# A change to a kernel

A Trainium2 kernel in raw Bass. Each change is traced through the code before it is run; then its result is given, and at the end why.

## The inputs

From the reference program:

~~~python
D_MODEL = 2048
BATCH = 1
SEQ = 512
DEPTH = 2
CHUNK = 64
HEAD_DIM = 64
D_MIX = D_MODEL
A_HEADS = (D_MIX // 2) // HEAD_DIM
A_WIDTH = A_HEADS * HEAD_DIM
A_LEFT_CHUNKS = 8
A_BAND = (A_LEFT_CHUNKS + 1) * CHUNK
MAX_REL_DIST = 128
B_HEADS = (D_MIX - A_WIDTH) // HEAD_DIM
B_WIDTH = B_HEADS * HEAD_DIM
B_KV_HEADS = max(1, B_HEADS // 8)
B_KV_WIDTH = B_KV_HEADS * HEAD_DIM
B_WINDOW = 128
B_BAND_CHUNKS = max(1, B_WINDOW // CHUNK)
B_BAND = B_BAND_CHUNKS * CHUNK
ROPE_THETA = 10000.0
EPS = 1e-6
NEG = -1e30
COL_SIZES = [A_WIDTH, A_WIDTH, A_WIDTH, A_WIDTH, B_WIDTH, B_KV_WIDTH, B_KV_WIDTH, B_WIDTH]
D_IN = sum(COL_SIZES)
SPLITS = [int(v) for v in np.cumsum(COL_SIZES)[:-1]]
kernel_name = "hybrid_chunked_relbias_swa_sink_gated"
_drawn_inputs = setup_inputs
def setup_inputs(seed: int = 0) -> dict:
    key = jax.random.key(seed)
    ks = jax.random.split(key, 8)
    x = jax.random.normal(ks[0], (BATCH, SEQ, D_MODEL), jnp.float32)
    norm_g = 1.0 + 0.02 * jax.random.normal(ks[1], (DEPTH, D_MODEL), jnp.float32)
    w_in = jax.random.normal(ks[2], (DEPTH, D_MODEL, D_IN), jnp.float32) * (D_MODEL ** -0.5)
    a_rel_bias = 0.1 * jax.random.normal(ks[3], (DEPTH, A_HEADS, 2 * MAX_REL_DIST + 1), jnp.float32)
    b_sinks = 0.5 * jax.random.normal(ks[4], (DEPTH, B_HEADS), jnp.float32)
    w_out = jax.random.normal(ks[5], (DEPTH, D_MIX, D_MODEL), jnp.float32) * (D_MIX ** -0.5)
    final_norm_g = 1.0 + 0.02 * jax.random.normal(ks[6], (D_MODEL,), jnp.float32)
    return {"x": x, "norm_g": norm_g, "w_in": w_in, "a_rel_bias": a_rel_bias,
            "b_sinks": b_sinks, "w_out": w_out, "final_norm_g": final_norm_g}
def setup_inputs(seed=0):
    import zlib
    import numpy as np
    out = dict(_drawn_inputs(seed))
    spreads = {}
    factors = {'norm_g': 8.0, 'a_rel_bias': 8.0, 'b_sinks': 8.0, 'final_norm_g': 2.79}
    for name, (base, spread) in spreads.items():
        noise = np.random.default_rng([zlib.crc32(name.encode()), seed]).standard_normal(out[name].shape)
        drawn = base * np.exp(spread * noise) if base else spread * noise
        out[name] = __import__('jax').numpy.asarray(drawn.astype(out[name].dtype))
    for name, factor in factors.items():
        out[name] = (out[name] * factor).astype(out[name].dtype)
    return out
~~~

## The kernel

This version passes the check below. Parts that the changes do not touch are left out, as marked.

~~~python
from contextlib import ExitStack
import numpy as np
import concourse.bass as bass
from concourse import mybir
F32 = mybir.dt.float32
F32R = mybir.dt.float32r
ALU = mybir.AluOpType
ACT = mybir.ActivationFunctionType
P = 128
SEQ = 512
D_MODEL = 2048
DEPTH = 2
# ... lines 13 to 20 left out
SCALE = HEAD_DIM ** -0.5
NEG = -1e30
LOWEST = 3.0e38
KT = D_MODEL // P
QT = SEQ // P
PAIRS = A_WIDTH // P
PTS = 4
KC = KT // PTS
A_SLOTS = 4 * PAIRS
IN_TILES = (4 * A_WIDTH + 2 * B_WIDTH + 2 * KV_WIDTH) // P
OUT_TILES = D_MODEL // P
TILES = IN_TILES + OUT_TILES
W_PAD = 2
E_A = 8
E_B = 4
# ... lines 36 to 41 stand in the diff
X_DMAS = 8
POOL_OUT = [2, 5, 8, 11, 14]
VECTOR_OUT = [k for k in range(KT) if k not in POOL_OUT]
EXT = 640
# ... lines 46 to 48 left out
N_CONST = 5
def trunk(nc, xT, w, rb, sinks, gains, cos, sin, eye, flip, ext, xs, out):
    with ExitStack() as ctx:
        def sb(name, shape, dt=F32):
            return ctx.enter_context(nc.sbuf_tensor(name, shape, dt))
        def bank(name):
            return ctx.enter_context(nc.psum_tensor(name, [P, SEQ], F32))
        def sem(name):
            return ctx.enter_context(nc.semaphore(name))
        act_hi = sb("act_hi", [P, KT, SEQ], F32R)
        act_lo = sb("act_lo", [P, KT, SEQ], F32R)
        xy = sb("xy", [P, KT, SEQ])
# ... lines 61 to 63 left out
        strips = sb("strips", [P, 2, SEQ])
        q_st = sb("q_st", [P, 2, SEQ], F32R)
        k_hi2 = sb("k_hi2", [P, 2, SEQ], F32R)
        k_lo2 = sb("k_lo2", [P, 2, SEQ], F32R)
        v_st = sb("v_st", [P, 1536], F32R)
# ... lines 69 to 75 stand in the diff
        eye_sb = sb("eye_sb", [P, P])
        flip_sb = sb("flip_sb", [P, P])
        ones_sb = sb("ones_sb", [P, P])
        mask_b = sb("mask_b", [P, 192])
        gain_sb = sb("gain_sb", [P, (DEPTH + 1) * KT])
        nsink = sb("nsink", [P, DEPTH * 2 * PAIRS])
        psink = sb("psink", [P, DEPTH * 2 * PAIRS])
        psink_now = sb("psink_now", [P, 2])
        nsink_now = sb("nsink_now", [P, 2])
        eps_sb = sb("eps_sb", [P, 1])
        nmax = sb("nmax", [P, 2, 2])
        psum_e = sb("psum_e", [P, 2, 2])
# ... lines 88 to 94 stand in the diff
        acc = [t_graw, t_gate]
        ext_sb = temp[0:2 * PAIRS * DEPTH, 0:2, :].rearrange("p a b -> p (a b)")[:, 0:EXT]
        a_v = v_st[:, 0:1024].rearrange("p (t c) -> p t c", t=QT)
        b_v = v_st[:, :].rearrange("p (g t c) -> p g t c", g=2, t=QT)
# ... lines 99 to 102 left out
        const_in = sem("const_in")
# ... lines 104 to 110 left out
        x_ready = sem("x_ready")
        x_stored = sem("x_stored")
        h_hi_done = sem("h_hi_done")
        h_lo_done = sem("h_lo_done")
# ... lines 115 to 120 stand in the diff
        sq_even_done = sem("sq_even_done")
        nsink_set = sem("nsink_set")
        acc_done = [sem("acc_done0"), sem("acc_done1")]
        ms_done = sem("ms_done")
# ... lines 125 to 133 left out
        rope_cos = sem("rope_cos")
        rope_done = sem("rope_done")
# ... lines 136 to 151 left out
        y_done = sem("y_done")
        y_hi_done = sem("y_hi_done")
        y_lo_done = [sem("y_lo_done0"), sem("y_lo_done1")]
        res_in = [sem("res_in0"), sem("res_in1")]
# ... lines 156 to 165 left out
        def tile0(L):
            return L * TILES
        def pair_a(L, a):
            return L * (2 * PAIRS) + a
        def pair_b(L, b):
            return L * (2 * PAIRS) + b + PAIRS
# ... lines 172 to 177 left out
        def att_a(L, a):
            return "a", pair_a(L, a), L * V_LAYER + a, step_a(L, a), 0
        def att_b(L, b, kv):
            return "b", pair_b(L, b), L * V_LAYER + PAIRS, step_b(L, b), kv
        def xy_tile(j):
            if isinstance(j, int):
                return xy[:, j, :]
            return xy[:, bass.ds(j, 1), :].rearrange("p o s -> p (o s)")
# ... lines 186 to 196 left out
        def carry_wait(eng):
            eng.sem_inc(carried, 1)
        @block.sync
        def _(sp):
            def prefetch(T, s):
                sp.wait_ge(w_lo_done, T * PTS + (s + 1) * PTS)
                sp.dma_start(w_raw[:, s % 2, :], w_v[bass.ds(T * P + (s + 2) * P, P), :]).then_inc(w_in[s % 2], 16)
            def load_strips(L, a):
                pair = ext[bass.ds((L * PAIRS + a) * 2, 2), :]
                top = bass.AP(tensor=pair.tensor, offset=pair.offset, ap=[[1, 64], [EXT, 2], [1, SEQ]])
                end = bass.AP(tensor=pair.tensor, offset=pair.offset + 64, ap=[[1, 64], [EXT, 2], [1, SEQ - CHUNK]])
                sp.dma_start(strips[0:64, :, :], top).then_inc(strips_in, 16)
                sp.dma_start(strips[64:P, :, 0:SEQ - CHUNK], end).then_inc(strips_in, 16)
# ... lines 210 to 219 stand in the diff
            for c in range(X_DMAS):
                sp.dma_start(xy[:, c * n:(c + 1) * n, :], xT_v[:, c * n:(c + 1) * n, :]).then_inc(x_in[c], 16)
            sp.dma_start(w_raw[:, 1, :], w[1]).then_inc(w_in[1], 16)
            sp.dma_start(ext_sb[:, EXT - REL:EXT], rb).then_inc(rb_in, 16)
            sink_rows = bass.AP(tensor=sinks.tensor, offset=sinks.offset, ap=[[0, P], [1, DEPTH * 2 * PAIRS]])
            sp.dma_start(psink[:, :], sink_rows).then_inc(const_in, 16)
            for dst, src in ((cos_sb, cos), (sin_sb, sin), (eye_sb, eye), (flip_sb, flip)):
                sp.dma_start(dst[:, :], src).then_inc(const_in, 16)
# ... lines 228 to 237 stand in the diff
                with sp.Fori(1, PAIRS) as u:
                    for s in range(4):
                        prefetch(T + u * 4, s)
                    load_strips(L, u)
# ... lines 242 to 246 left out
                sp.wait_ge(q_done, pair_b(L, PAIRS))
                sp.wait_ge(x_stored, L * (16 * OUT_TILES) + 16)
                for s in range(2):
                    load_residual(L, s, s)
                for s in range(2):
# ... lines 252 to 259 stand in the diff
            for k in range(KT):
                if k in POOL_OUT:
                    sp.wait_ge(out_made[1], POOL_OUT.index(k) + 1)
                else:
# ... lines 264 to 270 stand in the diff
                wh = w_hi[:, n % 2, k * P:(k + 1) * P]
                wl = w_lo[:, n % 2, k * P:(k + 1) * P]
# ... lines 273 to 279 stand in the diff
                    if ready is not None:
                        ready(k)
                    last = k == KT - 1
# ... lines 283 to 288 stand in the diff
                pe.wait_ge(proj_free, v)
                for t in range(QT):
                    mm = pe.transpose(ps_o[0][:, t * P:(t + 1) * P], t_v[:, t * P:(t + 1) * P], eye_sb[:, :])
                mm.then_inc(v_turned, 1)
# ... lines 293 to 304 left out
            def turn_a(e0, e):
# ... lines 306 to 309 left out
                for kt in range(i + 1):
                    mm = pe.transpose(ps_t[e % 2][:, kt * P:(kt + 1) * P], probs[:, e % 2, kt * P:(kt + 1) * P],
                                      flip_sb[:, :])
                mm.then_inc(turned, 1)
            def values_a(v, e0, h):
# ... lines 315 to 317 left out
                for kt in range(QT):
                    for part in (pt_hi, pt_lo):
                        mm = pe.matmul(ps_o[h][:, kt * P:SEQ], a_v[:, kt, h * P:(h + 1) * P],
                                       part[:, kt * (PT_STEP + P):kt * PT_STEP + SEQ],
                                       start=(kt == 0 and part is pt_hi), stop=(kt == QT - 1 and part is pt_lo))
                mm.then_inc(o_done, 1)
            def scores_b(g, v, e0, e, kv):
# ... lines 325 to 330 left out
                for i in (2 * j, 2 * j + 1):
# ... lines 332 to 336 left out
                    mm = pe.matmul(dst, qs, k_lo2[:, kv, keys], start=False, stop=True)
                mm.then_inc(s_done, 1)
            def turn_b(e0, e):
                j = e % 2
                pe.wait_ge(normed, e0 + (e + 1))
                if e >= 2:
                    pe.wait_ge(pt_done, e0 + (e - 1))
                c = 0
                for i in (2 * j, 2 * j + 1):
                    for half in range(2):
                        if i == 0 and half == 0:
                            continue
                        src = (i % 2) * 256 + half * P
                        mm = pe.transpose(ps_t[e % 2][:, c:c + P], probs[:, e % 2, src:src + P], eye_sb[:, :])
                        c += P
                mm.then_inc(turned, 1)
            def values_b(v, e0, h, kv):
# ... lines 354 to 356 left out
                for kt in range(QT):
                    n = min(256, SEQ - kt * P)
                    for part in (pt_hi, pt_lo):
                        mm = pe.matmul(ps_o[h][:, kt * P:kt * P + n], b_v[:, kv, kt, h * 64:h * 64 + P],
                                       part[:, h * PT_B + kt * 256:h * PT_B + kt * 256 + n], start=(kt == 0 and part is pt_hi),
                                       stop=(kt == QT - 1 and part is pt_lo), skip_group_check=True)
                mm.then_inc(o_done, 1)
            def attend(att, p):
                if att is None:
                    return
                kind, g, v, e0, kv = att
                if kind == "a":
                    if p in PV_A:
                        values_a(v, e0, PV_A.index(p))
                    if 2 <= p < 2 + E_A:
                        turn_a(e0, p - 2)
# ... lines 373 to 382 stand in the diff
                for s in range(slots):
                    wait_bank(T, s)
                    for pt in range(PTS):
                        p = s * PTS + pt
# ... lines 387 to 401 stand in the diff
                    if s == 3:
                        wait_bank(T, s)
                    for pt in range(PTS):
                        project(T, s, pt, ready=(lambda k: pe.wait_ge(h_lo_done, L * KT + (k + 1))) if s == 0 else None,
# ... lines 406 to 411 stand in the diff
                unit(T + (A_SLOTS + 4), 2, att_b(L, 0, 0), True)
                with pe.Fori(2, PAIRS // 2 + 1) as u:
                    unit(T + (u * 2 + (A_SLOTS + 2)), 2, att_b(L, u - 1, 0), False)
                with pe.Fori(PAIRS // 2 + 1, PAIRS) as u:
                    unit(T + (u * 2 + (A_SLOTS + 2)), 2, att_b(L, u - 1, 1), False)
                O = T + IN_TILES
# ... lines 418 to 420 left out
                wait_bank(O, 0)
                for pt in range(PTS):
                    attend(last_att, pt)
                    for k in range(pt % 2 * 8, min(pt % 2 * 8 + 8, KT - 1)):
                        dst, wh, wl = ps_proj[0][:, :], w_hi[:, 0, k * P:(k + 1) * P], w_lo[:, 0, k * P:(k + 1) * P]
                        if pt < 2:
                            if k % KC == 0:
                                pe.wait_ge(w_lo_done, O * PTS + (k // KC + 1))
# ... lines 429 to 431 left out
                        else:
                            y_ready(k)
                            mm = pe.matmul(dst, wh, act_lo[:, k, :], start=False, stop=False)
                mm.then_inc(part_done, 1)
                wait_bank(O, 1)
                for pt in range(PTS):
                    attend(last_att, PTS + pt)
                    project(O, 1, pt, ks=[k for k in range(pt * KC, (pt + 1) * KC) if k < KT - 1])
                for s in range(2):
                    project(O, s, PTS - 1, ks=[KT - 1], ready=y_ready if s == 0 else None)
                with pe.Fori(1, OUT_TILES // 2) as o:
# ... lines 443 to 449 stand in the diff
            def copy(dst, src, scale=1.0):
                return nc.scalar.activation(dst, src, ACT.Copy, scale=scale)
            def split_w(T, s, c, part=None):
# ... lines 453 to 456 left out
                if c == (0 if part is None else PTS - 1):
                    act.wait_ge(proj_done, T + s)
# ... lines 459 to 463 left out
            def hi_v_b(v):
                act.wait_ge(v_turned, v + 1)
                for kv in range(2):
                    src = ps_o[0][:, :].rearrange("p (t r c) -> p t r c", t=QT, c=64)[:, :, kv, :]
                    copy(b_v[:, kv, :, 0:64], src)
                    last = copy(b_v[:, kv, :, 128:192], src)
                last.then_inc(v_hi_done, 1)
            def hi_q(src_ready, g, reverse):
                src_ready()
                for h in range(2):
                    rows = slice(64 * h, 64 * h + 64)
                    dst = q_st[rows, h, :].rearrange("p (t c) -> p t c", t=QT)
                    src = t_q[rows, :].rearrange("p (t c) -> p t c", t=QT)
                    last = copy(dst, src[:, :, ::-1] if reverse else src, scale=SCALE)
                last.then_inc(q_hi_done, 1)
            def hi_k(src_ready):
                src_ready()
                for h in range(2):
                    for half in range(2):
                        last = copy(k_hi2[64 * half:64 * half + 64, h, :], t_k[64 * h:64 * h + 64, :])
                last.then_inc(k_hi_done, 1)
            def swap(T, s, src):
                act.wait_ge(proj_free, T + (s + 1))
                for r in range(4):
                    last = copy(t_sw[32 * r:32 * r + 32, :], src[32 * (r ^ 1):32 * (r ^ 1) + 32, :])
                last.then_inc(swapped, 1)
            def hi_p(kind, g, e0, e):
                if kind == "a" and e == QT:
                    act.wait_ge(o_done, g * 2 + 1)
                act.wait_ge(turned, e0 + (e + 1))
                dst, src = turned_views(kind, pt_hi[:, :], ps_t[e % 2], e)
                copy(dst, src).then_inc(pt_hi_done, 1)
# ... lines 496 to 504 left out
            def softmax_b(e0, e, other):
# ... lines 506 to 515 left out
                for t in range(2):
                    last = copy(rows[t], rows[t], scale=rden[:, e % 2, t:t + 1])
                last.then_inc(normed, 1)
            def half_out(g, h):
                act.wait_ge(o_done, g * 2 + (h + 1))
                copy(t_ot[64 * h:64 * h + 64, :], ps_o[h][64 - 64 * h:128 - 64 * h, :]).then_inc(o_half, 1)
            def gate(T, s, g):
                act.wait_ge(proj_free, T + (s + 1))
                nc.scalar.activation(t_gate, t_graw, ACT.Tanh).then_inc(tanh_done, 1)
# ... lines 525 to 534 stand in the diff
                    other()
            def square(L, j, half, par):
                act.wait_ge(x_ready, (L + 1) * KT + (j + 1))
                act.wait_ge(acc_done[par], (L + 1) * (KT // 2) + half)
                nc.scalar.activation(sq[par], xy_tile(j), ACT.Square).then_inc(sq_done, 1)
            def unit(T, L, slots, att, last, nxt):
                for s in range(slots):
                    for pt in range(PTS):
                        p = s * PTS + pt
                        attend(att, p, lambda: split_w(T, s + 1, pt))
                        if p == 1 and last == "va":
                            hi_v_a(att[2])
                        if p == 1 and last == "vb":
                            hi_v_b(att[2])
                        if p == 1 and att is not None:
                            gate(T, -4 if att[0] == "a" or last == "vb" else -1, att[1])
                        duties(T, L, p, nxt)
            def duties(T, L, p, nxt):
                kind, g, v = nxt
                if kind == "a":
                    if p == 8:
                        hi_q(lambda: act.wait_ge(proj_free, T + 2), g, True)
                    if p == 13:
                        hi_k(lambda: act.wait_ge(proj_free, T + 3))
                if kind == "b0":
                    if p == 8:
                        swap(T, 1, t_q)
                    if p == 10:
                        hi_q(lambda: act.wait_ge(rope_done, L * ROPES + 1), g, False)
                    if p == 12:
                        swap(T, 2, t_k)
                    if p == 14:
                        hi_k(lambda: act.wait_ge(rope_done, L * ROPES + 2))
                if kind == "b":
                    if p == 4:
                        swap(T, 0, t_q)
                    if p == 6:
                        hi_q(lambda: act.wait_ge(rope_done, v), g, False)
# ... lines 573 to 576 left out
            act.wait_ge(const_set, N_SET)
            act.wait_ge(gains_in, 16)
            act.wait_ge(w_in[0], 16)
            for c in range(PTS):
# ... lines 581 to 588 stand in the diff
                for s in range(4):
                    for pt in range(PTS):
                        p = s * PTS + pt
                        if p == 2 * PTS:
# ... lines 593 to 595 left out
                    if s == 0:
                        with act.If(L < 1):
                            for j in range(1, KT, 2):
                                if j >= 3:
                                    act.wait_ge(acc_done[1], j // 2)
                                nc.scalar.activation(sq[1], xy[:, j, :], ACT.Square).then_inc(sq_done, 2)
# ... lines 602 to 605 left out
                with act.Fori(2, PAIRS // 2 + 1) as u:
                    unit(T + (u * 2 + (A_SLOTS + 2)), L, 2, att_b(L, u - 1, 0), "g",
                         ("b", pair_b(L, u), L * ROPES + (u + 2)))
                with act.Fori(PAIRS // 2 + 1, PAIRS) as u:
                    unit(T + (u * 2 + (A_SLOTS + 2)), L, 2, att_b(L, u - 1, 1), "g",
                         ("b", pair_b(L, u), L * ROPES + (u + 2)))
# ... lines 612 to 621 stand in the diff
                for p in range(2 * PTS):
                    if p < PTS:
                        other = (lambda: None) if p == 0 else (lambda: split_w(O, 1, p - 1))
                    else:
                        other = (lambda: None) if p == PTS else (lambda: split_w(O, 2, p - PTS - 1, L))
# ... lines 627 to 637 left out
                with act.Fori(1, OUT_TILES // 2) as o:
                    for s in range(2):
                        for pt in range(PTS):
                            split_w(O + o * 2, s + 1, pt)
                            if pt == 0:
# ... lines 643 to 649 stand in the diff
        @block.vector
        def _(dve):
            def low(dst, src, hi, scale=None):
                if scale is None:
                    return nc.vector.tensor_tensor(dst, src, hi, ALU.subtract)
# ... lines 655 to 660 left out
            def take(T, s, dst, scale=1.0, ps=None):
                dve.wait_ge(proj_done, T + (s + 2))
                nc.vector.scalar_tensor_tensor(out=dst, in0=(ps or ps_proj[s % 2])[:, :], scalar=scale, in1=rstd[:, :],
                                               op0=ALU.mult, op1=ALU.mult).then_inc(proj_free, 1)
            def lo_q(g, reverse):
                dve.wait_ge(q_hi_done, g + 1)
                for h in range(2):
# ... lines 668 to 670 left out
                    src = t_q[own, :].rearrange("p (t c) -> p t c", t=QT)
                    last = low(dst, src[:, :, ::-1] if reverse else src, hi, SCALE)
                last.then_inc(q_done, 1)
            def lo_k(v):
                dve.wait_ge(k_hi_done, v + 1)
                for h in range(2):
                    own = slice(64 * h, 64 * h + 64)
                    for half in range(2):
                        last = low(k_lo2[64 * half:64 * half + 64, h, :], t_k[own, :], k_hi2[own, h, :].bitcast(F32))
                last.then_inc(k_done, 1)
# ... lines 681 to 686 left out
            def lo_v_b(v):
                dve.wait_ge(v_hi_done, v + 1)
                for kv in range(2):
                    last = low(b_v[:, kv, :, 64:128],
                               ps_o[0][:, :].rearrange("p (t r c) -> p t r c", t=QT, c=64)[:, :, kv, :],
                               v_st[:, :].bitcast(F32).rearrange("p (g t c) -> p g t c", g=2, t=QT)[:, kv, :, 0:64])
                last.then_inc(v_done, 1)
# ... lines 694 to 703 left out
            def bias_b(e0, e):
# ... lines 705 to 707 left out
                for t in range(2):
                    c0 = P if 2 * j + t == 0 else CHUNK
                    cols = slice(t * 256 + c0, t * 256 + 256)
                    last = nc.vector.tensor_tensor_reduce(
# ... lines 712 to 714 left out
                last.then_inc(biased, 1)
            def invert(kind, e0, e, b_steps):
# ... lines 717 to 719 left out
                else:
                    nc.vector.tensor_tensor(denom[:, e % 2, :], psum_e[:, e % 2, :], sink_e[:, e % 2, :],
                                            ALU.add).then_inc(den_done, 1)
                    dve.wait_ge(den_done, b_steps + (e + 1))
                    nc.vector.reciprocal(rden[:, e % 2, :], denom[:, e % 2, :]).then_inc(rden_done, 1)
            def lo_p(kind, e0, e):
                dve.wait_ge(pt_hi_done, e0 + (e + 1))
                dst, src = turned_views(kind, pt_lo[:, :], ps_t[e % 2], e)
                hi, _ = turned_views(kind, pt_hi[:, :].bitcast(F32), ps_t[e % 2], e)
                low(dst, src, hi).then_inc(pt_done, 1)
            def sum_halves(g, h, tile):
                dve.wait_ge(o_half, g * 2 + (h + 1))
                rows = slice(64 * h, 64 * h + 64)
                nc.vector.tensor_tensor(xy_rows(rows, tile), ps_o[h][rows, :], t_ot[rows, :],
                                        ALU.add).then_inc(o_sum, 1)
# ... lines 735 to 738 left out
            def gated(g, tile):
                dve.wait_ge(o_sum, g * 2 + 2)
                dve.wait_ge(gate_done, g + 1)
                nc.vector.tensor_tensor(xy_tile(tile), xy_tile(tile), t_gate, ALU.mult).then_inc(y_done, 1)
            def gate(g):
                dve.wait_ge(tanh_done, g + 1)
                nc.vector.scalar_tensor_tensor(out=t_gate, in0=t_gate, scalar=1.0, in1=t_graw, op0=ALU.add,
                                               op1=ALU.mult).then_inc(gate_done, 1)
            def take_sinks(L, b):
                col = (L * PAIRS + b) * 2
                nc.vector.tensor_copy(nsink_now[:, :], nsink[:, bass.ds(col, 2)]).then_inc(sink_copied, 1)
                nc.vector.tensor_copy(psink_now[:, :], psink[:, bass.ds(col, 2)]).then_inc(sink_copied, 1)
                dve.wait_ge(sink_copied, col + 2)
# ... lines 752 to 776 stand in the diff
                    if p == 8:
                        dve.wait_ge(ext_out, 16)
                        take(T, 0, t_graw, 0.5)
                    if p == 12:
                        take(T, 2, t_k, ps=ps_o[0])
                    kind = "a" if p != 12 else None
                if kind == "a":
                    if p == 8:
                        take(T, 1, t_q)
                        lo_q(g, True)
                    if p == 12:
                        take(T, 2, t_k)
                    if p == 13:
                        lo_k(v)
                if kind == "b0":
                    if p == 8:
                        take(T, 1, t_q)
                    if p == 10:
                        lo_q(g, False)
                    if p == 12:
# ... lines 797 to 819 stand in the diff
                dve.wait_ge(proj_done, n + 2)
                dve.wait_ge(res_in[par], (L * (OUT_TILES // 2) + half) * 16 + 16)
                nc.vector.tensor_tensor(xy_tile(j), ps_proj[par][:, :], res[par], ALU.add
                                        ).then_inc(x_ready, 1)
                dve.wait_ge(x_ready, L * KT + (KT + 1 + j))
                dve.sem_inc(proj_free, 1)
            def sum_odd(L, j, half):
# ... lines 827 to 829 left out
                else:
                    dve.wait_ge(acc_done[1], L * (KT // 2) + half)
                    nc.vector.tensor_tensor(acc[1], acc[1], sq[1], ALU.add).then_inc(acc_done[1], 1)
# ... lines 833 to 842 left out
            nc.vector.memset(strips[64:P, :, SEQ - CHUNK:SEQ], NEG).then_inc(const_set, 1)
            for c in range(PTS):
                split_w(0, 0, c)
            with dve.Fori(0, DEPTH) as L:
                T = tile0(L)
                for k in range(KT):
                    dve.wait_ge(h_hi_done, L * KT + (k + 1))
                    low(act_lo[:, k, :], xy[:, k, :], act_hi[:, k, :].bitcast(F32),
                        gain_sb[:, bass.ds(L * KT + k, 1)]).then_inc(h_lo_done, 1)
                for s in range(4):
                    for pt in range(PTS):
# ... lines 854 to 860 stand in the diff
                            dve.wait_ge(rb_in, 16)
                            far = bass.AP(tensor=ext_sb.tensor, offset=ext_sb.offset + (EXT - REL),
                                          ap=[list(ext_sb.ap[0]), [0, EXT - REL]])
                            nc.vector.tensor_copy(ext_sb[:, 0:EXT - REL], far).then_inc(ext_made, 1)
                            dve.wait_ge(const_in, 16 * N_CONST)
                            nc.vector.tensor_scalar(nsink[:, :], psink[:, :], -1.0, None, ALU.mult).then_inc(nsink_set, 1)
                            dve.wait_ge(nsink_set, 1)
                            for j in range(1, KT, 2):
                                sum_odd(0, j, j // 2)
# ... lines 870 to 887 stand in the diff
                    if k % 2:
# ... lines 889 to 908 stand in the diff
                split_w(O, 2, PTS - 1)
                residual(L, 0, 0, 0, O)
                for first in (True, False):
# ... lines 912 to 921 left out
                    else:
                        with dve.Fori(2, OUT_TILES // 2) as o:
                            body(o)
# ... lines 925 to 931 stand in the diff
                                               op0=ALU.mult, op1=ALU.mult).then_inc(out_made[0], 1)
        @block.gpsimd
        def _(pool):
            def sum_even(L, j, half):
                pool.wait_ge(sq_done, L * KT + (j + 1))
                if isinstance(half, int) and half == 0:
                    carry_wait(pool)
                    nc.gpsimd.tensor_copy(acc[0], sq[0]).then_inc(acc_done[0], 1)
# ... lines 940 to 951 stand in the diff
                if j >= 4:
                    pool.wait_ge(acc_done[0], j // 2)
                last = nc.gpsimd.tensor_tensor(dst, xy[:, j, :], xy[:, j, :], ALU.mult)
                if j == 0:
                    last.then_inc(acc_done[0], 1)
                else:
                    last.then_inc(sq_even_done, 1)
                    pool.wait_ge(sq_even_done, j // 2)
                    pool.wait_ge(acc_done[0], j // 2)
                    nc.gpsimd.tensor_tensor(acc[0], acc[0], sq[0], ALU.add).then_inc(acc_done[0], 1)
            pool.wait_ge(ext_made, 1)
# ... lines 963 to 977 stand in the diff
                                            ALU.subtract).then_inc(y_lo_done[0], 1)
                sum_even(L + 1, 0, 0)
                with pool.Fori(1, OUT_TILES // 2) as o:
                    sum_even(L + 1, o * 2, o)
            pool.wait_ge(rstd_done, DEPTH + 1)
            for i, k in enumerate(POOL_OUT):
                pool.wait_ge(gained, i + 1)
                nc.gpsimd.tensor_tensor(xy[:, k, :], xy[:, k, :], rstd[:, :], ALU.mult).then_inc(out_made[1], 1)
# ... lines 986 to 1004 left out
def kernel(**inputs):
# ... lines 1006 to 1009 left out
    for layer in range(DEPTH):
        for n in range(TILES):
            src = (w_in[layer][:, tile_columns()[n]:tile_columns()[n] + P] if n < IN_TILES
# ... lines 1013 to 1031 left out
    xs = nc.dram_tensor("xs", ((DEPTH + 1) * D_MODEL, SEQ), F32, kind="Internal").ap()
# ... lines 1033 to 1036 left out
~~~

## The check

Each version is built for the chip and then run in the instruction-level simulator with its race detector on. The run must end, and the outputs must be finite and agree with the reference within bounds. A version can fail by a data race, a semaphore race, a deadlock, NaN or inf, wrong values, a read of memory that it has not written, or a refusal by the build. The simulator fills memory that was never written with NaN and refuses most reads of bytes that still belong to an earlier tile. The race detector takes semaphore waits and drains, with what follows from them, as order. Queue order serves between TensorE's matmuls and transposes, except in the row-tile case below; on another engine it does not order a compute instruction's write after an earlier compute instruction's read, whatever the distance. It also counts as data races, when nothing orders them, two engines on one PSUM bank and 32-partition quadrant, reads included; two matmuls from different row tiles of one tiling mode into one bank and quadrant; and two Pool instructions in which different Q7 cores both read or both write the same 16 partitions, the cores being counted from each operand's start partition. A wait on an engine's compute instruction covers its earlier compute instructions. Most reads of SBUF or PSUM bytes last written under another tensor's name are refused, padding included.

## Change 1, to the kernel above

~~~diff
--- before.py
+++ after.py
@@ -36,6 +36,7 @@
 E_LAYER = PAIRS * (E_A + E_B)
 V_LAYER = PAIRS + 1
 ROPES = PAIRS + 1
+ROWS_LAYER = 2 * (PAIRS - 1) * (PTS - 1)
 PV_A = (6, 11)
 PV_B = (5, 7)
 N_SET = 7
@@ -69,7 +70,7 @@
         pt_hi = sb("pt_hi", [P, PT_COLS], F32R)
         pt_lo = sb("pt_lo", [P, PT_COLS], F32R)
         probs = sb("probs", [P, 2, SEQ])
-        temp = sb("temp", [P, 6, SEQ])
+        temp = sb("temp", [P, 7, SEQ])
         rstd = sb("rstd", [P, SEQ])
         cos_sb = sb("cos_sb", [P, SEQ])
         sin_sb = sb("sin_sb", [P, SEQ])
@@ -88,7 +89,7 @@
         sink_e = sb("sink_e", [P, 2, 2])
         denom = sb("denom", [P, 2, 2])
         rden = sb("rden", [P, 2, 2])
-        t_q, t_k, t_sw, t_ot, t_gate, t_graw = (temp[:, i, :] for i in range(6))
+        t_q, t_k, t_sw, t_ot, t_gate, t_graw, t_cos = (temp[:, i, :] for i in range(7))
         t_v = t_q
         res = [t_q, t_k]
         sq = [t_sw, t_ot]
@@ -115,6 +116,7 @@
         w_hi_done = sem("w_hi_done")
         w_lo_done = sem("w_lo_done")
         proj_done = sem("proj_done")
+        rows_done = sem("rows_done")
         part_done = sem("part_done")
         proj_free = sem("proj_free")
         sq_done = sem("sq_done")
@@ -210,10 +212,9 @@
             def load_residual(L, j, par):
                 sp.dma_start(res[par], xs[bass.ds(L * (KT * P) + j * P, P), :]).then_inc(res_in[par], 16)
             def store_x(L, j):
-                sp.wait_ge(x_ready, L * KT + (j + (KT + 1)))
-                sp.dma_start(xs[bass.ds(L * (KT * P) + (j + KT) * P, P), :], xy[:, j, :]
-                             if isinstance(j, int) else xy[:, bass.ds(j, 1), :].rearrange("p o s -> p (o s)")
-                             ).then_inc(x_stored, 16)
+                with sp.If(L < DEPTH - 1):
+                    sp.wait_ge(x_ready, L * KT + (j + (KT + 1)))
+                    sp.dma_start(xs[bass.ds(L * (KT * P) + (j + KT) * P, P), :], xy_tile(j)).then_inc(x_stored, 16)
             sp.dma_start(w_raw[:, 0, :], w[0]).then_inc(w_in[0], 16)
             sp.dma_start(gain_sb[:, :], gains).then_inc(gains_in, 16)
             n = KT // X_DMAS
@@ -228,10 +229,13 @@
             for c in range(X_DMAS):
                 sp.wait_ge(x_in[c], 16)
                 sp.sem_inc(x_ready, n)
-            sp.dma_start(xs[0:D_MODEL, :], xT).then_inc(x_stored, 16)
             with sp.Fori(0, DEPTH) as L:
                 T = tile0(L)
-                for s in range(4):
+                for s in range(2):
+                    prefetch(T, s)
+                with sp.If(L < 1):
+                    sp.dma_start(xs[0:D_MODEL, :], xT).then_inc(x_stored, 16)
+                for s in range(2, 4):
                     prefetch(T, s)
                 sp.wait_ge(ext_out, 16)
                 load_strips(L, 0)
@@ -252,8 +256,9 @@
                     prefetch(T + IN_TILES, s)
                 with sp.Fori(1, OUT_TILES // 2) as o:
                     for s in range(2):
+                        sp.wait_ge(x_ready, L * KT + (o * 2 + (s + KT - 1)))
+                        load_residual(L, o * 2 + s, s)
                         store_x(L, o * 2 + (s - 2))
-                        load_residual(L, o * 2 + s, s)
                         prefetch(T + (o * 2 + IN_TILES), s)
                 for s in range(2):
                     store_x(L, OUT_TILES - 2 + s)
@@ -264,7 +269,7 @@
                     sp.wait_ge(out_made[0], VECTOR_OUT.index(k) + 1)
                 sp.dma_start(out[k * P:(k + 1) * P, :], xy[:, k, :]).then_inc(out_stored, 16)
             sp.wait_ge(out_stored, 16 * KT)
-            sp.wait_ge(x_stored, 16 + DEPTH * 16 * OUT_TILES)
+            sp.wait_ge(x_stored, 16 + (DEPTH - 1) * 16 * OUT_TILES)
         @block.tensor
         def _(pe):
             def product(dst, n, k, start, stop):
@@ -273,7 +278,7 @@
                 pe.matmul(dst, wh, act_hi[:, k, :], start=start, stop=False)
                 pe.matmul(dst, wh, act_lo[:, k, :], start=False, stop=False)
                 return pe.matmul(dst, wl, act_hi[:, k, :], start=False, stop=stop)
-            def project(T, s, pt, ks=None, ready=None, ps=None):
+            def project(T, s, pt, ks=None, ready=None, ps=None, count=False):
                 ps = ps_proj[s % 2] if ps is None else ps
                 pe.wait_ge(w_lo_done, T * PTS + (s * PTS + pt + 1))
                 for k in (range(pt * KC, (pt + 1) * KC) if ks is None else ks):
@@ -283,6 +288,8 @@
                     mm = product(ps[:, :], s, k, k == 0, last)
                     if last:
                         mm.then_inc(proj_done, 1)
+                if count:
+                    mm.then_inc(rows_done, 1)
             def wait_bank(T, s):
                 pe.wait_ge(proj_free, T + (s - 1))
             def turn_v(v):
@@ -373,10 +380,10 @@
                     if p < E_A:
                         scores_a(g, v, e0, p)
                 else:
+                    if 2 <= p < 2 + E_B:
+                        turn_b(e0, p - 2)
                     if p in PV_B:
                         values_b(v, e0, PV_B.index(p), kv)
-                    if 2 <= p < 2 + E_B:
-                        turn_b(e0, p - 2)
                     if p < E_B:
                         scores_b(g, v, e0, p, kv)
             def unit(T, slots, att, last_is_v):
@@ -387,15 +394,15 @@
                         attend(att, p)
                         if last_is_v and p == 1:
                             turn_v(T)
-                        project(T, s, pt)
+                        project(T, s, pt, count=slots == 2 and s == 1 and pt < PTS - 1)
             def mean_square(L):
                 for par in range(2):
                     pe.wait_ge(acc_done[par], L * (KT // 2) + KT // 2)
                 pe.matmul(ps_s[0][:, :], ones_sb[:, :], acc[0], start=True, stop=False)
                 pe.matmul(ps_s[0][:, :], ones_sb[:, :], acc[1], start=False, stop=True).then_inc(ms_done, 1)
             pe.sem_inc(proj_done, 1)
+            pe.sem_inc(rows_done, PTS - 1)
             pe.wait_ge(const_set, N_SET)
-            pe.wait_ge(const_in, 16 * N_CONST)
             with pe.Fori(0, DEPTH) as L:
                 T = tile0(L)
                 for s in range(4):
@@ -406,6 +413,7 @@
                                 ps=ps_o[0] if s == 2 else None)
                     if s == 1:
                         mean_square(L)
+                pe.wait_ge(const_in, 16 * N_CONST)
                 with pe.Fori(1, PAIRS) as u:
                     unit(T + u * 4, 4, att_a(L, u - 1), True)
                 unit(T + A_SLOTS, 4, att_a(L, PAIRS - 1), True)
@@ -443,7 +451,7 @@
                     for s in range(2):
                         wait_bank(O + o * 2, s)
                         for pt in range(PTS):
-                            project(O + o * 2, s, pt)
+                            project(O + o * 2, s, pt, count=s == 1 and pt < PTS - 1)
             mean_square(DEPTH)
         @block.scalar
         def _(act):
@@ -525,10 +533,10 @@
             def attend(att, p, other=lambda: None):
                 kind, g, v, e0, kv = att
                 steps, pv = (E_A, PV_A) if kind == "a" else (E_B, PV_B)
+                if 2 <= p < 2 + steps:
+                    hi_p(kind, g, e0, p - 2)
                 if p in pv:
                     half_out(g, pv.index(p))
-                if 2 <= p < 2 + steps:
-                    hi_p(kind, g, e0, p - 2)
                 if p < steps:
                     (softmax_a if kind == "a" else softmax_b)(e0, p, other)
                 else:
@@ -581,8 +589,11 @@
                 copy(w_hi[:, 0, chunk(c)], w_raw[:, 0, chunk(c)]).then_inc(w_hi_done, 1)
             with act.Fori(0, DEPTH) as L:
                 T = tile0(L)
-                act.wait_ge(proj_done, T + 1)
                 for k in range(KT):
+                    if k % KC == 0 and k // KC < PTS - 1:
+                        act.wait_ge(rows_done, L * ROWS_LAYER + (k // KC + 1))
+                    if k == KT - KC:
+                        act.wait_ge(proj_done, T + 1)
                     act.wait_ge(x_ready, L * KT + (k + 1))
                     nc.scalar.activation(act_hi[:, k, :], xy[:, k, :], ACT.Copy,
                                          scale=gain_sb[:, bass.ds(L * KT + k, 1)]).then_inc(h_hi_done, 1)
@@ -612,10 +623,12 @@
                 O = T + IN_TILES
                 att = att_b(L, PAIRS - 1, 1)
                 def hi_y(k):
-                    if k == 0:
+                    if k % KC == 0 and k // KC < PTS - 1:
+                        act.wait_ge(rows_done, L * ROWS_LAYER + (ROWS_LAYER // 2 + k // KC + 1))
+                    if k == KT - KC:
                         act.wait_ge(proj_done, O + 1)
-                    if k in (0, KT - 1):
-                        act.wait_ge(y_done, pair_b(L, PAIRS - 1) + (1 if k == KT - 1 else 0))
+                    if k in (0, KT - 2, KT - 1):
+                        act.wait_ge(y_done, pair_b(L, PAIRS - 1) + {0: -1, KT - 2: 0, KT - 1: 1}[k])
                     copy(act_hi[:, k, :], xy[:, k, :]).then_inc(y_hi_done, 1)
                 for k in range(8):
                     hi_y(k)
@@ -643,7 +656,6 @@
                                 square(L, o * 2 + (s - 1), o + (s - 1), 1 - s)
                 square(L, OUT_TILES - 1, OUT_TILES // 2 - 1, 1)
             root(DEPTH)
-            act.wait_ge(x_stored, 16 + DEPTH * 16 * OUT_TILES)
             for k in POOL_OUT:
                 nc.scalar.activation(xy[:, k, :], xy[:, k, :], ACT.Copy,
                                      scale=gain_sb[:, DEPTH * KT + k:DEPTH * KT + k + 1]).then_inc(gained, 1)
@@ -752,25 +764,23 @@
             def attend(att, p, L, ab, tile, other=lambda: None):
                 kind, g, v, e0, kv = att
                 steps, pv = (E_A, PV_A) if kind == "a" else (E_B, PV_B)
-                if kind == "b" and p == 0:
-                    take_sinks(L, ab)
                 if p < steps:
                     if kind == "a":
                         bias_a(v, L * PAIRS + ab, e0, p)
                     else:
                         bias_b(e0, p)
+                if 2 <= p < 2 + steps:
+                    lo_p(kind, e0, p - 2)
                 if p in pv:
                     h = pv.index(p)
                     sum_halves(g, h, tile)
                     if h == 1:
                         gated(g, tile)
-                if 2 <= p < 2 + steps:
-                    lo_p(kind, e0, p - 2)
                 other()
                 if p < steps:
                     invert(kind, e0, p, (L * PAIRS + ab) * E_B)
             def duties(T, L, p, nxt):
-                kind, g, v = nxt
+                kind, g, v, b = nxt
                 if p == PTS and kind in ("a", "b0"):
                     take(T, 0, t_graw, 0.5)
                 if kind == "a_first":
@@ -797,23 +807,28 @@
                         take(T, 2, t_k)
                     if p == 14:
                         lo_k(v)
+                        take_sinks(L, b)
                 if kind == "b":
-                    if p == 4:
-                        take(T, 0, t_q)
                     if p == 6:
                         lo_q(g, False)
+                        take_sinks(L, b)
             def unit(T, L, slots, att, ab, tile, last, nxt):
                 for s in range(slots):
                     for pt in range(PTS):
                         p = s * PTS + pt
-                        if p == 0:
-                            take(T, -1, t_v if last in ("va", "vb") else t_graw, 1.0 if last in ("va", "vb") else 0.5)
+                        if p == 0 and last in ("va", "vb"):
+                            take(T, -1, t_v)
+                        if p == PTS and nxt[0] == "b":
+                            take(T, 0, t_q)
                         attend(att, p, L, ab, tile, lambda: split_w(T, s + 1, pt))
+                        if p == 0 and last == "g":
+                            take(T, -1, t_graw, 0.5)
                         if p == 1:
                             if last == "va":
                                 lo_v_a(att[2])
                             if last == "vb":
                                 lo_v_b(att[2])
+                        if p == 2:
                             gate(att[1])
                         duties(T, L, p, nxt)
             def residual(L, j, half, par, n):
@@ -854,7 +869,7 @@
                         p = s * PTS + pt
                         if p == 2 * PTS:
                             invert_root(L)
-                        duties(T, L, p, ("a_first", pair_a(L, 0), L * V_LAYER))
+                        duties(T, L, p, ("a_first", pair_a(L, 0), L * V_LAYER, None))
                         split_w(T, s + 1, pt)
                     if s == 0:
                         with dve.If(L < 1):
@@ -870,18 +885,18 @@
                 dve.wait_ge(x_stored, L * (16 * OUT_TILES) + 16)
                 carry_wait(dve)
                 with dve.Fori(1, PAIRS) as u:
-                    unit(T + u * 4, L, 4, att_a(L, u - 1), u - 1, u - 1, "va", ("a", pair_a(L, u), L * V_LAYER + u))
+                    unit(T + u * 4, L, 4, att_a(L, u - 1), u - 1, u - 1, "va", ("a", pair_a(L, u), L * V_LAYER + u, None))
                 unit(T + A_SLOTS, L, 4, att_a(L, PAIRS - 1), PAIRS - 1, PAIRS - 1, "va",
-                     ("b0", pair_b(L, 0), L * V_LAYER + PAIRS))
+                     ("b0", pair_b(L, 0), L * V_LAYER + PAIRS, 0))
                 dve.wait_ge(pads_zero, L + 1)
                 carry_wait(dve)
-                unit(T + (A_SLOTS + 4), L, 2, att_b(L, 0, 0), 0, PAIRS, "vb", ("b", pair_b(L, 1), None))
+                unit(T + (A_SLOTS + 4), L, 2, att_b(L, 0, 0), 0, PAIRS, "vb", ("b", pair_b(L, 1), None, 1))
                 with dve.Fori(2, PAIRS // 2 + 1) as u:
                     unit(T + (u * 2 + (A_SLOTS + 2)), L, 2, att_b(L, u - 1, 0), u - 1, u + (PAIRS - 1), "g",
-                         ("b", pair_b(L, u), None))
+                         ("b", pair_b(L, u), None, u))
                 with dve.Fori(PAIRS // 2 + 1, PAIRS) as u:
                     unit(T + (u * 2 + (A_SLOTS + 2)), L, 2, att_b(L, u - 1, 1), u - 1, u + (PAIRS - 1), "g",
-                         ("b", pair_b(L, u), None))
+                         ("b", pair_b(L, u), None, u))
                 O = T + IN_TILES
                 att = att_b(L, PAIRS - 1, 1)
                 def lo_y(k):
@@ -889,20 +904,20 @@
                         dve.wait_ge(y_hi_done, L * KT + (k + 1))
                         low(act_lo[:, k, :], xy[:, k, :], act_hi[:, k, :].bitcast(F32)).then_inc(y_lo_done[1], 1)
                 for p in range(2 * PTS):
-                    if p == 0:
-                        take(O, -1, t_graw, 0.5)
                     if p < PTS:
                         other = (lambda: None) if p == 0 else (lambda: split_w(O, 1, p - 1))
                     else:
                         other = (lambda: None) if p == PTS else (lambda: split_w(O, 2, p - PTS - 1))
                     attend(att, p, L, PAIRS - 1, 2 * PAIRS - 1, other)
                     if p == 0:
+                        take(O, -1, t_graw, 0.5)
                         for k in range(8):
                             lo_y(k)
                     if p == 1:
-                        gate(att[1])
                         for k in range(8, KT - 1):
                             lo_y(k)
+                    if p == 2:
+                        gate(att[1])
                     if p == PTS - 1:
                         split_w(O, 1, PTS - 1)
                 lo_y(KT - 1)
@@ -925,7 +940,6 @@
                 residual(L, OUT_TILES - 1, OUT_TILES // 2 - 1, 1, O + (OUT_TILES - 1))
                 sum_odd(L + 1, OUT_TILES - 1, OUT_TILES // 2 - 1)
             invert_root(DEPTH)
-            dve.wait_ge(x_stored, 16 + DEPTH * 16 * OUT_TILES)
             for k in VECTOR_OUT:
                 nc.vector.scalar_tensor_tensor(out=xy[:, k, :], in0=xy[:, k, :],
                                                scalar=gain_sb[:, DEPTH * KT + k:DEPTH * KT + k + 1], in1=rstd[:, :],
@@ -940,12 +954,13 @@
                 else:
                     pool.wait_ge(acc_done[0], L * (KT // 2) + half)
                     nc.gpsimd.tensor_tensor(acc[0], acc[0], sq[0], ALU.add).then_inc(acc_done[0], 1)
-            def rope(T, s, src, r):
+            def rope(n, src, r):
+                pool.wait_ge(proj_free, n + 1)
+                nc.gpsimd.tensor_tensor(t_cos, src, cos_sb[:, :], ALU.mult).then_inc(rope_cos, 1)
                 pool.wait_ge(swapped, r + 1)
-                nc.gpsimd.tensor_tensor(src, src, cos_sb[:, :], ALU.mult).then_inc(rope_cos, 1)
                 nc.gpsimd.tensor_tensor(t_sw, t_sw, sin_sb[:, :], ALU.mult).then_inc(rope_cos, 1)
                 pool.wait_ge(rope_cos, r * 2 + 2)
-                nc.gpsimd.tensor_tensor(src, src, t_sw, ALU.add).then_inc(rope_done, 1)
+                nc.gpsimd.tensor_tensor(src, t_cos, t_sw, ALU.add).then_inc(rope_done, 1)
             for j in range(0, KT, 2):
                 pool.wait_ge(x_in[j * X_DMAS // KT], 16)
                 dst = acc[0] if j == 0 else sq[0]
@@ -963,15 +978,16 @@
             pool.dma_start(ext, ext_sb[:, :]).then_inc(ext_out, 16)
             pool.wait_ge(const_in, 16 * N_CONST)
             with pool.Fori(0, DEPTH) as L:
-                rope(None, None, t_q, L * ROPES)
-                rope(None, None, t_k, L * ROPES + 1)
+                B = tile0(L) + A_SLOTS
+                rope(B + 1, t_q, L * ROPES)
+                rope(B + 2, t_k, L * ROPES + 1)
                 pool.wait_ge(turned, step_b(L, 0))
                 carry_wait(pool)
                 for c in (0, 256):
                     last = nc.gpsimd.memset(probs[:, :, c:c + CHUNK], 0.0)
                 last.then_inc(pads_zero, 1)
                 with pool.Fori(1, PAIRS) as b:
-                    rope(None, None, t_q, L * ROPES + (b + 1))
+                    rope(B + (b * 2 + 2), t_q, L * ROPES + (b + 1))
                 for k in range(0, KT, 2):
                     pool.wait_ge(y_hi_done, L * KT + (k + 1))
                     nc.gpsimd.tensor_tensor(act_lo[:, k, :], xy[:, k, :], act_hi[:, k, :].bitcast(F32),
~~~

### Trace

1. Hunks in order.
- ROWS_LAYER is added. `temp` grows to 7 slots, with `t_cos` new, and semaphore `rows_done` is new.
- `store_x` runs only for L < DEPTH-1. The xT-to-xs DMA moves after two prefetches. `load_residual` gets its own x_ready wait. The final x_stored counts change.
- PE: `project(count=)`, turn_b before values_b, and the const_in wait moved.
- ACT: hi_p before half_out, rows_done waits for act_hi, a new y_done table, and one x_stored wait gone.
- DVE: lo_p before sum_halves, take_sinks in duties, take(T,0,t_q) before attend, the graw take after attend(0), gate at p=2, and one x_stored wait gone.
- Pool: rope waits proj_free itself and writes t_cos.

2. Constants: PAIRS = 8, KT = 16, PTS = 4, KC = 4. IN_TILES = 6400/128 = 50, OUT_TILES = 16, TILES = 66, A_SLOTS = 32. ROWS_LAYER = 2·7·3 = 42.

3. Does rows_done reach its targets? PE starts it at 3. Two-slot units are u=1, 2..4 and 5..7, so 7·3 = 21. The output loop o=1..7 adds 21, so a layer adds 42. `hi_y(0)` in layer 0 waits 21+0+1 = 22. Six units give 3+18 = 21, and pt 0 of tile T+49 gives 22, which is the last matmul reading act_hi/act_lo rows 0..3. k=4 and 8 wait 23 and 24; k=12 waits proj_done O+1 = 51. Layer 1's h waits 43: 3+21+18 = 42, then o=7, s=1, pt 0 gives 43. pt < 3 never includes k=15, so no matmul gets two increments. Counts agree.

4. Does hi_y read finished xy tiles? `pair_b(L,7)` is 16L+15. k=0 waits 14, covering tiles 0..13; k=14 waits 15, k=15 waits 16. One y_done per `gated`, in tile order 0..15. The DVE may still write xy tile 14, which is read only under the second wait. Closed.

5. Residuals. x_ready starts at 8·2 = 16, so tile j of layer L finishes at 16L+17+j. `load_residual(o*2+s, s)` overwrites the buffer of tile 2o+s-2, finished at 16L+2o+s+15, exactly the new wait. o=1,s=0 waits 17; o=7,s=1 waits 30. Stores: 16 + 16·16 = 272. Layer 1 waits on SP and DVE are 256+16 = 272, and the final wait is 16+256 = 272. Layer 1 has no DMA reading xy, so the two removed waits guarded nothing new. ACT squares of xy are covered through sq_done, acc_done and ms_done before root and the final scaling.

6. Can moving the xs DMA stall? prefetch(T,1) needs w_lo_done 8, which DVE makes in slot 0 before its x_stored wait. No cycle. The DMA reads xT and writes xs, and both waits for 16 follow it.

7. const_in on PE: slots 0..3 use ones_sb (const_set) only. eye_sb and flip_sb are first used in `unit`, after the moved wait. DVE and Pool have their own waits on it.

8. Reordered attend, kind a, p=6. PE runs values_a(0), then turn_a(4). ACT hi_p(4) waits o_done g*2+1, then turned. DVE lo_p(4) waits pt_hi_done. values_a(0) reads products of steps 0..3, whose lo_p(3) is at p=5. No cycle. Kind b, p=5: turn_b(3) waits normed e0+4 and pt_done e0+2, both earlier; ACT hi_p(3) needs that turn, then half_out(0) needs values_b(0), the next PE item. The three engines agree. The waits opening values_b are left out, but its next writes to ps_o follow DVE results of a later unit, after sum_halves.

9. Takes. For "g", take(T,-1) follows attend(0): PE slot 0 needs only proj_free T-1, slot 1 needs T. ACT's gate at p=1 waits T, and DVE's gate at p=2 waits tanh_done. take(T,0,t_q) at p=4 waits proj_done T+2, the end of PE's p=3, whose attention steps need DVE only up to p=3. Tile order of proj_free stays -1, 0. Does a later graw take overwrite t_graw under gate's read? In kind a, gate at p=2 precedes bias_a(3), whose biased feeds ACT, and invert(3) waits on ACT's result, so the read is covered before p=4. In the output phase take and gate fall likewise at p=0 and p=2; the ACT placement is left out.

10. take_sinks: b=0 at p=14 of b0, b=u at p=6 of unit u. Eight calls, and `col + 2` runs 2,4,..,16 and on. It overwrites nsink_now at p=6 while pair b-1 is active. ACT's last softmax_b is p=3, and DVE lo_p(3) at p=5 waits for ACT's hi_p(3), a later ACT instruction. ACT's readers of psink_now next follow bias_b through biased. Safe.

11. rope. Tiles: B+1 = T+33 is slot 1 of unit T+32, B+2 is slot 2; pair b is B+2b+2, so b=1 is T+36, b=7 is T+48, as the units have them. proj_free n+1 means tile n taken. t_cos is written by Pool, then read by the add after rope_cos 2r+2. The add overwrites src after both the swap read (`swapped`) and its own read.

12. Is t_cos rewritten while Pool's previous add may still read it? Pool order alone does not serve. rope r ends in rope_done, ACT hi_q waits it, DVE lo_q waits q_hi_done, and the later take raises the proj_free that rope r+1 waits for. From rope 0 to 1: lo_q at p=10, take t_k at p=12. From 1 to 2: lo_k at p=14, take at the next unit's p=4. Ordered every time.

13. Space, since 2 KiB is added. act_hi, act_lo and xy take 98304 bytes. Three two-slot weight buffers would take 49152 (their declarations are left out). strips, q_st and the two k buffers take 16384, v_st 6144, probs 4096, temp 14336, rstd/cos/sin 6144, eye/flip/ones 1536, mask 768, small ones about 600. Without the pt pair that is near 197464. values_b needs PT_B+896 columns, and if PT_B is the packed 896, the pair is 14336, total about 211800 against about 208 KiB (the Trainium skill's 224 less 16 KiB). PT_COLS is left out, and 2048 would exceed it. Printed lines do not force that.

14. Forecast: no ordering fault is found. The riskiest access is rope's write of t_cos over the prior add's read, closed by `pool.wait_ge(proj_free, n + 1)` through lo_q. The remaining doubt is the SBUF total. A pass is expected.

Verdict before the run: it passes the check (chance of passing: 83 in 100).

### Result

The version passed the check.

## Why change 1 passed

A near version failed with a data race:

~~~text
RaceCondition: Single-core race (core 0)
WRITE(temp) without proper synchronization with prior op WRITE(temp) that updates res_in0 to 144, but this WRITE only waited on res_in0 >= 128. Both are SDMA packets (numbered per (queue, engine) ring, over the whole run, in the order their producers registered them): prior is packets on HWDGE queue of SP (qSPDynamicHW) engines 0,1,2,3,4,5,6,7,8,9,10,11,12,13,14,15 (#198 on engine 0); current is packets on HWDGE queue of SP (qSPDynamicHW) engines 0,1,2,3,4,5,6,7,8,9,10,11,12,13,14,15 (#202 on engine 0): same ring (engine 0), but no packet from #198 up to (not including) #202 carries DMB or WB, [cut]
[cut]
~~~

From that version to this one:

~~~diff
--- before.py
+++ after.py
@@ -257,6 +257,7 @@
                 with sp.Fori(1, OUT_TILES // 2) as o:
                     for s in range(2):
+                        sp.wait_ge(x_ready, L * KT + (o * 2 + (s + KT - 1)))
+                        load_residual(L, o * 2 + s, s)
                         store_x(L, o * 2 + (s - 2))
-                        load_residual(L, o * 2 + s, s)
                         prefetch(T + (o * 2 + IN_TILES), s)
                 for s in range(2):
~~~

The place most easily broken is SP's reload of `res[par]`. `store_x` now keeps both its `x_ready` wait and its store under `sp.If(L < DEPTH - 1)`, so in layer 1 it orders nothing. In the near version, `load_residual` followed that call and had no wait of its own.

The message shows this. Layer 0 makes eight loads per half, so `res_in0` reaches 128. Layer 1's first load raises it to 144. The next load into the same buffer, likely `o` = 1, `s` = 0, had only 128 behind it. Ring numbers #198 and #202 fit two first loads, two prefetches, then that load.

The passing version adds `sp.wait_ge(x_ready, L * KT + (o * 2 + (s + KT - 1)))` in front. At `L` = 1, `o` = 1, `s` = 0 it waits for 33. SP starts `x_ready` at 16 and layer 0 adds 16, so 33 is tile 0 of layer 1. DVE raises it with the add that reads `res[0]`, after waiting for `res_in[0]` at 144. The wait therefore orders the new load after both the earlier load and its reader.

The message rejects same-ring order here. The Trainium skill's DMA page, "Two DMAs through the same engine are not ordered", says the same.

On a chip. No chip run of this version is shown, and a pass in the simulator leaves that open.

The trace in hindsight. The forecast was right. Step 5 decided it: it named the separate wait and matched it to the tile that frees the buffer, `16L+2o+s+15`. It worked the layer 0 values 17 and 30. The layer 1 value 33 follows from its formula, though it did not say that the guarded store no longer waits there.



Step 13 left the SBUF total open because `PT_COLS` and the weight buffers are not printed; the build settles that it fits. Steps 8 and 9 rested partly on left-out lines of `values_b`, `bias_a` and ACT's output phase. The pass reports no fault there in the simulator.

To carry over. When a wait moves under a condition together with the DMA it stood before, check every later DMA on that queue that relied on it, in the iteration where the condition is false. When another engine reads the buffer, a reload needs a wait that covers the buffer's previous load and its reader.
